# A change to a kernel

A Trainium2 kernel in Tile. Each change is traced through the code before it is run; then its result is given, and at the end why.

## The inputs

From the reference program:

~~~python
D_MODEL = 1024
BATCH = 1
SEQ = 1024
DEPTH = 1
D_MIX = 2 * D_MODEL
D_A = D_MIX // 2
D_B = D_MIX - D_A
A_GROUPS = 8
A_GROUP_DIM = D_A // A_GROUPS
A_CHUNK = 128
B_HEADS = 4
B_DK = D_B // 2 // B_HEADS
B_DV = D_B // B_HEADS
B_GATE_RANK = 16
B_GATE_TAU = 16.0
B_CHUNK = 64
D_IN = 3 * D_A + 2 * B_HEADS * B_DK + 2 * D_B + B_GATE_RANK
EPS = 1e-6
_first_inputs = first_inputs
_narrow_inputs = first_inputs
D_PLE = 256
M_HEADS = 4
M_HEAD_DIM = 128
M_WIDTH = M_HEADS * M_HEAD_DIM
M_CONV = 5
M_CHUNK = 64
N_GATE = 4 * M_HEADS
A_HEADS = 8
A_KV_HEADS = 2
A_HEAD_DIM = 64
A_WIDTH = A_HEADS * A_HEAD_DIM
A_KV_WIDTH = A_KV_HEADS * A_HEAD_DIM
A_GROUP = A_HEADS // A_KV_HEADS
WINDOW = 128
A_BLOCK = 128
MIX_WIDTH = M_WIDTH + A_WIDTH
IN_WIDTH = 4 * M_WIDTH + N_GATE + A_WIDTH + 2 * A_KV_WIDTH
D_FF = ((-(-8 * D_MODEL // 3) + 255) // 256) * 256
ALPHA = (2 * DEPTH) ** 0.25
BETA = (8 * DEPTH) ** -0.25
LN_EPS = 1e-5
MH_EPS = 1e-6
_first_inputs_2 = second_inputs
def setup_inputs(seed=0):
    out = dict(first_inputs(seed))
    for name, value in second_inputs(seed + 1).items():
        if name != "x":
            out[name + "_2"] = value
    for name, value in third_inputs(seed + 2).items():
        if name != "x":
            out[name + "_3"] = value
    return out
def setup_inputs(seed=0):
    import zlib
    import numpy as np
    out = dict(_drawn_inputs(seed))
    spreads = {}
    factors = {}
    for name, (base, spread) in spreads.items():
        noise = np.random.default_rng([zlib.crc32(name.encode()), seed]).standard_normal(out[name].shape)
        drawn = base * np.exp(spread * noise) if base else spread * noise
        out[name] = __import__('jax').numpy.asarray(drawn.astype(out[name].dtype))
    for name, factor in factors.items():
        out[name] = (out[name] * factor).astype(out[name].dtype)
    return out
~~~

## The kernel

This version passes the check below. Parts that the changes do not touch are left out, as marked.

~~~python
import math
from contextlib import ExitStack
import numpy as np
import concourse.bass as bass
import concourse.tile as tile
from concourse import mybir
from concourse.masks import make_identity
F32 = mybir.dt.float32
F32R = mybir.dt.float32r
U32 = mybir.dt.uint32
AF = mybir.ActivationFunctionType
ALU = mybir.AluOpType
AX = mybir.AxisListType
PSUM = bass.MemoryType.PSUM
DRAM = bass.MemoryType.DRAM
S = 1024
D = 1024
P = 128
NT = S // P
KT = D // P
# ... lines 21 to 24 left out
class Core:
    def __init__(self, ctx, tc):
# ... lines 27 to 35 left out
        self.ps_tr = ctx.enter_context(tc.tile_pool(name="ps_tr", bufs=2, space=PSUM))
        self.ps_mx = ctx.enter_context(tc.tile_pool(name="ps_mx", bufs=3, space=PSUM))
        self.ps_pv = ctx.enter_context(tc.tile_pool(name="ps_pv", bufs=1, space=PSUM))
        self.dram = ctx.enter_context(tc.tile_pool(name="scratch", bufs=1, space=DRAM))
# ... lines 40 to 46 left out
    def piece(self, src, n=512, kp=KP, scale=None, pool=None):
# ... lines 48 to 51 left out
        if scale is None:
            nc.scalar.copy(w[:, 1], raw)
# ... lines 54 to 69 left out
    def new_T(self, T=None):
        halves = 2 if T is None else 1
        T = ([], []) if T is None else T
        for _ in range(halves):
# ... lines 74 to 76 left out
    def put_T(self, T, m, src, k0=0, kt=KT):
        nc = self.nc
        hi, lo = T[0][m // 4], T[1][m // 4]
        cs = slice((m % 4) * P, (m % 4) * P + P)
        for j in range(0, kt, 4):
            nk = min(4, kt - j)
            pt = self.ps_tr.tile([P, 4, P], F32, name="pt", tag="tr")
# ... lines 84 to 86 left out
    def part(self, hi, lo, src):
        self.nc.scalar.copy(hi, src)
        self.nc.vector.tensor_sub(lo, src, hi.bitcast(F32))
    def tm_steps(self, T, W, m, ps, c0, n, ks=None, start=True, stop=True, every=3):
        nc = self.nc
        hi, lo = T[0][m // 4], T[1][m // 4]
        cs = slice((m % 4) * P, (m % 4) * P + P)
# ... lines 94 to 128 left out
    def bc_row(self, pool, src, n=D, tag=None, bufs=None):
        t = pool.tile([P, n], F32, name="bc", tag=tag, **({} if bufs is None else {"bufs": bufs}))
        self.nc.sync.dma_start(t, src.to_broadcast([P, n]))
        return t
# ... lines 133 to 144 left out
def chain(*gens):
    for g in gens:
        yield from g
def after(ready, gen):
    while not ready():
        yield 0.0, 2.0
    yield from gen
class Stream:
    def __init__(self, gen, total):
        self.gen, self.total, self.spent, self.ready, self.over = gen, total, 0.0, 0.0, False
        self.base = self.past = 0.0
        self.goal = total
    def far(self):
        return self.base + (1.0 - self.base) * (self.spent - self.past) / self.goal
    def step(self, t, others):
        r = next(self.gen, StopIteration)
        if r is StopIteration:
            self.over = True
            return t
        if r[0] and not self.spent:
            self.base = min([s.far() for s in others if s.spent], default=0.0)
            self.base = min(max(self.base, 0.0), 0.99)
        self.spent += r[0]
        self.ready = t + r[0] + r[1]
        return t + r[0]
def weave(*streams, back=()):
    every = [*streams, *(s for s, _ in back)]
    for s in streams:
        s.goal, s.past, s.base = s.total - s.past, s.spent, 0.0
    for s, share in back:
        s.goal, s.past, s.base = max(share, 0.1), s.spent, 0.0
    for s in every:
        s.ready = 0.0
    t = 0.0
    while any(not s.over for s in streams):
        live = [s for s in every if not s.over]
        ready = [s for s in live if s.ready <= t] or [min(live, key=lambda s: s.ready)]
        s = min(ready, key=Stream.far)
        t = s.step(max(t, s.ready), [x for x in live if x is not s])
def ln_rows(c, x, sums, g, b, junk, eps=1e-5, sums2=None, fast=False):
# ... lines 185 to 187 left out
    if sums.shape[-1] == 2:
        nc.vector.tensor_scalar(nm, sums[:, 0:1], sums[:, 1:2], -1.0 / D, op0=ALU.add, op1=ALU.mult)
    else:
        nc.vector.tensor_scalar_mul(nm, sums, -1.0 / D)
    nc.scalar.activation(junk, x, AF.Square, bias=nm, accum_out=rs)
    nc.vector.tensor_scalar(rs, rs, 1.0 / D, eps, op0=ALU.mult, op1=ALU.add)
# ... lines 194 to 201 left out
def rows_of(c, w, ks, scale):
    out = []
    for x in range(0, len(ks), 2):
        k = ks[x:x + 2]
        at = slice(k[0], k[-1] + 1, max(k[-1] - k[0], 1))
# ... lines 207 to 209 left out
def out_early(c, w, scale, T, mix, runs, x, y, tile_x, tile_y, turned=()):
# ... lines 211 to 218 left out
    for m in range(NT):
        xt = tile_x(m, len(ks) * P)
        f = 0
        for a, b in runs:
            nc.sync.dma_start(xt[:, f:f + (b - a) * P], mix[m][:, a * P:b * P])
# ... lines 224 to 230 left out
    for j in range(2):
        W = rows_of(c, w[j], ks, scale)
        for m in range(NT):
            t = tile_y(m)
            cs = slice(j * 512, (j + 1) * 512)
            nc.sync.dma_start(t, x[m][:, cs])
            ps = c.mm_ps()
            yield from c.tm_steps(T, W, m, ps, 0, 512, ks=ks)
# ... lines 239 to 241 left out
def out_late(c, w, scale, T, ks, y, g, b, acc, T4, junk):
    nc = c.nc
    W = [rows_of(c, w[j], ks, scale) for j in range(2)]
    for m in range(NT):
        nc.sync.dma_start(acc[m], y[m])
        sm = c.small.tile([P, 2], F32, name="sm", tag="ss")
        for j in range(2):
            ps = c.mm_ps()
            yield from c.tm_steps(T, W[j], m, ps, 0, 512, ks=ks)
            a = acc[m][:, j * 512:(j + 1) * 512]
            nc.vector.scalar_tensor_tensor(a, a, 1.0, ps, op0=ALU.mult, op1=ALU.add, accum_out=sm[:, j:j + 1])
        ln_rows(c, acc[m], sm, g, b, junk)
        c.put_T(T4, m, acc[m])
        yield PASS * len(ks), 0.0
def block1(c, i, x1_out):
    nc, tc = c.nc, c.tc
    EPS = 1e-6
    cols, rows = i["cols"], i["rows"]
    with ExitStack() as ctx:
        pc = ctx.enter_context(tc.tile_pool(reuse_waits="tile", name="b1c", bufs=1))
        a_scr = c.dram.tile([NT, P, D], F32, name="a_scr", tag="a_scr")
        b_scr = c.dram.tile([NT, P, D], F32, name="b_scr", tag="b_scr")
        y_scr = c.dram.tile([NT, P, D], F32, name="y1", tag="y1")
        lr = pc.tile([16, S], F32, name="lr")
        with ExitStack() as actx:
            pa = actx.enter_context(tc.tile_pool(reuse_waits="tile", name="b1a", bufs=1))
            av = [pa.tile([P, D], F32, name=f"av{m}", tag=f"av{m}") for m in range(NT)]
            with ExitStack() as sctx:
                ps_ = sctx.enter_context(tc.tile_pool(reuse_waits="tile", name="b1p", bufs=2, side="right"))
                def load(m):
                    xt = ps_.tile([P, D], F32, name="xt", tag="xt", bufs=3)
# ... lines 273 to 275 left out
                preb = c.bc_row(ps_, rows["pre"], tag="pre", bufs=1)
                W = []
                T = c.new_T()
                for m in range(NT):
# ... lines 280 to 283 left out
                    jk = ps_.tile([P, D], F32, name="xs", tag="xs")
                    ss = c.small.tile([P, 1], F32, name="ss", tag="ss")
                    nc.scalar.activation(jk, xs[m], AF.Square, accum_out=ss)
                    nc.vector.tensor_scalar(ss, ss, 1.0 / D, EPS, op0=ALU.mult, op1=ALU.add)
# ... lines 288 to 301 left out
            agb = c.bc_row(pa, rows["a_ln_g"], tag="agb")
            abb = c.bc_row(pa, rows["a_ln_b"], tag="abb")
# ... lines 304 to 311 left out
            for half in range(2):
                ps = c.mm_ps(16)
                c.fm(T, W, half, ps, 0, 16)
                nc.scalar.copy(lr[:, half * 512:(half + 1) * 512], ps)
            nc.gpsimd.affine_select(wraw, wraw, pattern=[[0, 8], [-1, P]], compare_op=ALU.is_ge,
                                    fill=0.0, base=0, channel_multiplier=1)
            for g in range(0, 8, 4):
                pt = c.ps_tr.tile([P, 4, P], F32, name="pt", tag="tr")
                for j in range(4):
                    nc.tensor.transpose(pt[:, j], wraw[:, g + j], c.idn)
                nc.scalar.copy(wsT[:, g:g + 4], pt)
            for m in range(NT):
                st = c.small.tile([P, 2], F32, name="st", tag="st")
                c.ln_stats(av[m], D, st, eps=EPS)
# ... lines 326 to 355 left out
        with ExitStack() as gctx:
            pg = gctx.enter_context(tc.tile_pool(reuse_waits="tile", name="b1g", bufs=2))
# ... lines 358 to 371 left out
            def gates(h):
                t1 = pg.tile([P, S], F32, name="t1", tag="t1", bufs=1)
                t2 = pg.tile([P, S], F32, name="t2", tag="t2", bufs=1)
                for half in range(2):
                    ps = c.mx_ps()
                    sl = slice(half * 512, (half + 1) * 512)
# ... lines 378 to 397 left out
            def project(h, e1, e2, al):
# ... lines 399 to 403 left out
                for half in range(2):
                    sl = slice(half * 512, (half + 1) * 512)
                    tl = slice(half * 4, half * 4 + 4)
                    ps = c.mm_ps()
                    yield from c.fm_steps(T, W, half, ps, 0, P)
# ... lines 409 to 413 left out
                    yield from c.fm_steps(T, W, half, ps, P, P)
# ... lines 415 to 420 left out
            def values(h, W):
                v = pg.tile([P, NT, 256], F32, name="v", tag="v")
                for m in range(NT):
                    ps = c.mm_ps(n=256)
                    yield from c.tm_steps(T, W, m, ps, 256, 256)
                    nc.scalar.copy(v[:, m], ps)
                    yield PASS, 0.0
                return v
            def attend(h, q, qo, k0, ke, v, al):
# ... lines 430 to 439 left out
                for p in range(NT):
                    ts = slice(p * P, (p + 1) * P)
                    t1 = slice(p * P + 64, (p + 1) * P)
# ... lines 443 to 445 left out
                    kt = c.ps_tr.tile([P, 4, P], F32, name="pt", tag="tr")
# ... lines 447 to 451 left out
                    if p < NT - 1:
                        kz = pg.tile([P, P], F32, name="kz", tag="kt")
                        nc.scalar.copy(kz, kt[:, 0])
# ... lines 455 to 479 left out
            def gate_of(h):
                W = c.slab(i["w_bg"][h], n=256, kp=4)
                o = pg.tile([P, NT, 256], F32, name="o", tag="o")
                for m in range(NT):
                    ps = c.mm_ps(n=256)
                    yield from c.tm_steps(T, W, m, ps, 0, 256)
# ... lines 486 to 490 left out
            def heads():
                e = gates(0)
                for h in range(4):
                    if h == 3:
                        yield from gate_of(h)
                    q = yield from project(h, *e)
                    al, e = e[2], gates(h + 1) if h < 3 else None
                    v = yield from values(h, q[4])
                    if h < 3:
                        yield from gate_of(h)
                    ready[h] = (*q[:4], v, al)
            def attends():
                for h in range(4):
                    while h not in ready:
                        yield 0.0, 2.0
                    yield from attend(h, *ready[h])
                gate.clear()
            def part(m):
                xt = pg.tile([P, D], F32, name="xt", tag="q")
                nc.sync.dma_start(xt, b_scr[m])
                c.put_T(Tb, m, xt)
            def first_half():
                nonlocal Tb
                while len(ready) < 4:
                    yield 0.0, 2.0
                Ta = c.new_T()
                for m in range(NT):
                    xt = pg.tile([P, D], F32, name="xt", tag="q")
# ... lines 519 to 521 left out
                for j in range(2):
                    W = c.slab(i["w_out"][j])
                    for m in range(NT):
                        if j and m >= 4:
                            while gate:
# ... lines 527 to 530 left out
                        yield from c.tm_steps(Ta, W, m, ps, 0, 512)
                        y = pg.tile([P, 512], F32, name="y", tag="ke")
                        nc.scalar.copy(y, ps)
                        nc.sync.dma_start(y_scr[m][:, j * 512:(j + 1) * 512], y)
# ... lines 535 to 540 left out
            weave(Stream(heads(), 246), Stream(attends(), 90), Stream(first_half(), 90))
        with ExitStack() as octx:
            po_ = octx.enter_context(tc.tile_pool(reuse_waits="tile", name="b1o", bufs=1, side="right"))
            acc = [po_.tile([P, D], F32, name=f"acc{m}", tag=f"acc{m}") for m in range(NT)]
            postb = c.bc_row(po_, rows["post"], tag="postb")
            def norm(m):
                xt = po_.tile([P, D], F32, name="xt", tag="xt", bufs=2)
                nc.sync.dma_start(xt, i["x"][m])
                jk = po_.tile([P, D], F32, name="xs", tag="xs", bufs=2)
                ss = c.small.tile([P, 1], F32, name="ss", tag="ss")
                nc.scalar.activation(jk, acc[m], AF.Square, accum_out=ss)
                nc.vector.tensor_scalar(ss, ss, 1.0 / D, EPS, op0=ALU.mult, op1=ALU.add)
                c.rsqrt(ss, 1)
                nc.vector.scalar_tensor_tensor(acc[m], acc[m], ss, postb, op0=ALU.mult, op1=ALU.mult)
                nc.vector.tensor_add(acc[m], acc[m], xt)
                nc.sync.dma_start(x1_out[m], acc[m])
            for j in range(2):
                W = c.slab(i["w_out"][j], k0=8, k1=16, scale=bng)
                for m in range(NT):
                    if j == 0:
                        nc.sync.dma_start(acc[m], y_scr[m])
                    if j and m == 4:
                        T2 = c.new_T(([], []))
                    for x in {4: (0, 1), 5: (2,), 6: (3,)}.get(m, ()) if j else ():
                        c.put_T(T2, x, acc[x])
                    ps = c.mm_ps()
                    c.tm(Tb, W, m, ps, 0, 512)
                    a = acc[m][:, j * 512:(j + 1) * 512]
                    nc.vector.tensor_add(a, a, ps)
                    if j:
                        norm(m)
            c.new_T(T2)
            for m in range(4, NT):
# ... lines 574 to 580 stand in the diff
        self.c, self.i, self.T = c, i, T
        nc = c.nc
        cols = i["cols"]
        self.convw = pc.tile([P, 5, 8], F32, name="convw")
        nc.sync.dma_start(self.convw, cols["conv_w_2"])
        self.convb = pc.tile([P, 8], F32, name="convb")
        nc.sync.dma_start(self.convb, cols["conv_b_2"])
        for t in (self.convw.rearrange("p a b -> p (a b)"), self.convb):
            nc.vector.tensor_scalar_mul(t, t, 0.5)
        self.bg = pc.tile([P, 1], F32, name="bg")
        nc.sync.dma_start(self.bg, cols["b_gate_2"])
        self.ca, self.cwi, self.cem, self.cwa = (pc.tile([P, NT, 8], F32, name=n) for n in ("ca", "cwi", "cem", "cwa"))
        self.dec = pc.tile([P, 8, NT], F32, name="dec")
        self.m_scr = c.dram.tile([8, S], F32, name="m_scr", tag="m_scr")
        self.d_scr = c.dram.tile([8, NT], F32, name="d_scr", tag="d_scr")
        self.projected, self.done = {}, {}
    def gates(self, pr):
# ... lines 598 to 606 left out
        for half in range(2):
            ps = c.mm_ps()
            yield from c.fm_steps(self.T, W, half, ps, 0, P)
# ... lines 610 to 653 left out
        for src, dst in ((gi, self.ca), (gf, self.cwa), (rs, self.cwi), (b, self.cem)):
# ... lines 655 to 658 left out
            pt = c.ps_tr.tile([P, NT, 36], F32, name="pt", tag="tr")
# ... lines 660 to 674 left out
    def project(self, h):
# ... lines 676 to 678 left out
        for j in range(2):
            raw = self.raws[j]
            for half in range(2):
                ps = c.mm_ps()
                yield from c.fm_steps(self.T, W, half, ps, j * P, P)
                nc.scalar.copy(raw[:, 2 + half * 512:514 + half * 512], ps)
# ... lines 685 to 697 left out
        for m in range(NT):
            ps = c.mm_ps(n=256)
            yield from c.tm_steps(self.T, W, m, ps, 256, 256)
# ... lines 701 to 704 left out
    def mix(self, h, mix_scr):
# ... lines 706 to 718 left out
        while h not in self.projected:
# ... lines 720 to 722 left out
        hh = pg.tile([P, NT, P], F32, name="hh", tag="hh")
        seen = set()
        def chunk(n):
            ts = slice(n * P, (n + 1) * P)
            ps = c.mx_ps()
            nc.tensor.matmul(ps[:, :P], k[:, ts], q[:, ts], start=True, stop=True)
            pt = c.ps_tr.tile([P, 4, P], F32, name="pt", tag="tr")
# ... lines 730 to 733 left out
            nc.scalar.copy(kT[:, n], pt[:, 0])
        def step(d, n, C):
            r = 4 * d + h
            first = n == (0 if d == 0 else NT - 1)
# ... lines 738 to 744 left out
            if not first:
                nc.tensor.matmul(ps[:, 129:258], q[:, n * P:(n + 1) * P], C, start=True, stop=True)
            Cn = None
            if not last:
                Cn = pg.tile([P, 129], F32, name="C", tag="C", bufs=4)
                if first:
# ... lines 751 to 755 left out
            if first:
                nc.scalar.copy(cb, ps[:, 0:129])
# ... lines 758 to 765 left out
            if n in seen:
                nc.vector.scalar_tensor_tensor(hh[:, n], cb[:, :P], rd, hh[:, n], op0=ALU.mult, op1=ALU.add)
            else:
                nc.vector.tensor_scalar(hh[:, n], cb[:, :P], rd, None, op0=ALU.mult)
# ... lines 770 to 786 left out
        for n in range(NT):
            bn = c.small.tile([P, 6], F32, name="bn1", tag="bn1")
            nc.vector.bn_stats(bn, hh[:, n])
# ... lines 790 to 793 left out
        for n in range(NT):
            nc.vector.tensor_scalar(hh[:, n], hh[:, n], st[:, n, 0:1], rs[:, n:n + 1],
                                    op0=ALU.subtract, op1=ALU.mult)
        nc.vector.scalar_tensor_tensor(hh, to, 1.0, hh, op0=ALU.add, op1=ALU.mult)
        if h < 3:
            nc.sync.dma_start(mix_scr[:, :, h * P:(h + 1) * P].rearrange("m p n -> p m n"), hh)
        self.done[h] = hh
HALF = (slice(0, 64), slice(64, P))
class Window:
    def __init__(self, c, i, T, pool):
# ... lines 804 to 813 left out
        nc.sync.dma_start(self.sink, i["rows"]["attn_sink"].to_broadcast([P, 8]))
        nc.vector.tensor_scalar_mul(self.sink[:, 4:8], self.sink[:, 4:8], 16.0)
        self.projected, self.done, self.ready = set(), set(), False
    def kv(self):
# ... lines 818 to 821 left out
        for half in range(2):
            hs = slice(half * 512, (half + 1) * 512)
            vT = pool.tile([P, 512], F32, name="ao", tag="ao")
            for c0 in (P, 0):
                ps = c.mm_ps()
                yield from c.fm_steps(self.T, W, half, ps, c0, P)
                if c0:
                    nc.scalar.copy(vT, ps)
# ... lines 830 to 834 left out
            pt = c.ps_tr.tile([P, 4, P], F32, name="pt", tag="tr")
# ... lines 836 to 840 left out
    def stream(self, p, att_scr):
# ... lines 842 to 845 left out
        def queries(g):
            ts = slice(g % 2 * 256, g % 2 * 256 + 256)
            ps = c.mx_ps()[:, :256]
            yield from c.fm_steps([[t[g // 2][:, :, ts]] for t in self.T], W, 0, ps, 0, P)
# ... lines 850 to 860 left out
        yield from queries(0)
        yield from queries(1)
# ... lines 863 to 867 left out
        def scores(x):
# ... lines 869 to 871 left out
            b0, b1 = span(n)
            nk, j0 = (b1 - b0) * P, (b0 - n + 1) * P
            ps = c.mx_ps()
            qs, ks = slice(n % 2 * P, n % 2 * P + P), slice(b0 * P, b1 * P)
# ... lines 876 to 887 left out
        def turn(x, s):
            b0, b1 = span(x // 2)
            pt = c.ps_tr.tile([P, 4, P], F32, name="pt", tag="tr")
            for y in range(b1 - b0):
                nc.tensor.transpose(pt[:, y], s[:, y * P:(y + 1) * P], c.idn)
            pT = pool.tile([P, 3, P], F32, name="apT", tag="apT", bufs=2)
            nc.scalar.copy(pT[:, :b1 - b0], pt[:, :b1 - b0])
            return pT
        def weigh(n, pTs):
            b0, b1 = span(n)
# ... lines 898 to 900 left out
            for y in range(b1 - b0):
                for e in (1, 0):
                    me = slice(64 * e, 64 * e + 64)
                    nc.tensor.matmul(pv[me, n % 4], v[:, b0 + y, me], pTs[e][:, y], start=y == 0, stop=y == b1 - b0 - 1)
            if n % 4 == 3:
                o = pool.tile([P, 512], F32, name="ao", tag="ao")
                nc.scalar.copy(o, pv.rearrange("p a b -> p (a b)"))
                nc.sync.dma_start(att_scr[p][:, (n - 3) * P:(n + 1) * P], o)
        A, pTs = None, []
        for x in range(2 * NT + 2):
# ... lines 911 to 917 left out
            if x in (3, 7):
                yield from queries(x // 4 + 2)
        self.done.add(p)
def block2(c, i, T, x1_scr, x3_scr):
    nc, tc = c.nc, c.tc
    cols, rows = i["cols"], i["rows"]
    mix_scr = c.dram.tile([NT, P, D], F32, name="mix_scr", tag="mix_scr")
    att_scr = c.dram.tile([4, P, S], F32, name="att_scr", tag="att_scr")
    y_scr = c.dram.tile([NT, P, D], F32, name="y2", tag="y2")
    e_scr = c.dram.tile([NT, P, D], F32, name="e2", tag="e2")
    def ple(pool):
        T = ([], [])
        for half in range(2):
            raw = pool.tile([P, 2, 512], F32, name="praw", tag="e", bufs=2)
            nc.sync.dma_start(raw, i["pT_2"][:, :, half * 512:(half + 1) * 512])
            for t, n in zip(T, ("ph", "pl")):
                t.append(pool.tile([P, 2, 512], F32R, name=n, tag=f"{n}{half}"))
            c.part(T[0][half], T[1][half], raw)
        W = [c.slab(i["w2_ple_proj"][j], k0=0, k1=2) for j in range(2)]
        for m in range(NT):
            e = pool.tile([P, D], F32, name="e", tag="e", bufs=2)
            for j in range(2):
                ps = c.mx_ps()
                yield from c.tm_steps(T, W[j], m, ps, 0, 512)
                nc.scalar.copy(e[:, j * 512:(j + 1) * 512], ps)
                yield 2 * PASS, 0.0
            nc.sync.dma_start(e_scr[m], e)
    def pool(stack, name, side="left", bufs=1):
        return stack.enter_context(tc.tile_pool(reuse_waits="tile", name=name, bufs=bufs, side=side))
    with ExitStack() as ctx:
        mng = pool(ctx, "m_n").tile([P, 8], F32, name="mng")
# ... lines 949 to 962 stand in the diff
            heads = Stream(after(lambda: win.ready, chain(*(win.stream(p, att_scr) for p in range(4)))), 130)
            with ExitStack() as rctx:
                weave(Stream(lstm.gates(pool(rctx, "m_r", "right")), 12), Stream(win.kv(), 22), back=[(heads, 20)])
            c.pool_lo = True
            pg = pool(mctx, "m_g", "right")
            lstm.setup(pg)
            def out_gated():
                nonlocal T3
                while not (len(win.projected) == 4 and len(lstm.projected) == 4
                           and {0, 1, 2} <= lstm.done.keys() and len(win.done) == 4):
                    yield 0.0, 2.0
                T3 = c.new_T()
                yield from out_early(c, i["w2_out"], mng, T3, mix_scr, ((0, 3),), x1_scr, y_scr,
                                     lambda m, n: pg.tile([P, n], F32, name="xt", tag=f"raw{m % 2}"),
# ... lines 977 to 983 stand in the diff
                    nc.tensor.transpose(pt[:, x], lstm.done[3][:, 4 * half + x], c.idn)
                c.part(T3[0][half][:, 3], T3[1][half][:, 3], pt.rearrange("p a b -> p (a b)"))
        c.pool_lo = False
# ... lines 987 to 999 stand in the diff
                W = c.slab(i["w2_ffn_in"][g])
                hid = ([], [])
                for half in range(2):
                    hh = pf.tile([P, 2, 512], F32R, name="hh", tag=f"hh{half}")
                    hl = pf.tile([P, 2, 512], F32R, name="hl", tag=f"hl{half}")
                    for f in range(2):
                        pg = c.any_ps()
                        c.fm(T4, W, half, pg, f * P, P)
                        sg = pf.tile([P, 512], F32, name="sg", tag="sg")
                        nc.scalar.activation(sg, pg, AF.Silu)
                        pu = c.any_ps()
                        c.fm(T4, W, half, pu, 256 + f * P, P)
                        nc.vector.tensor_mul(sg, sg, pu)
                        nc.scalar.copy(hh[:, f], sg)
                        nc.vector.tensor_sub(hl[:, f], sg, hh[:, f].bitcast(F32))
                    hid[0].append(hh)
                    hid[1].append(hl)
                return hid
            def down(g, hid):
                W = [c.slab(i["w2_ffn_out"][j], k0=2 * g, k1=2 * g + 2) for j in range(2)]
                for m in range(NT):
                    for j in range(2):
                        ps = c.any_ps()
                        c.tm(hid, W[j], m, ps, 0, 512)
                        a = acc[m][:, j * 512:(j + 1) * 512]
# ... lines 1025 to 1033 left out
        with ExitStack() as lctx:
            pl = lctx.enter_context(tc.tile_pool(reuse_waits="tile", name="b2l", bufs=1))
# ... lines 1036 to 1038 left out
            for m in range(NT):
                if m == 4:
                    T5 = c.new_T(([], []))
                for x in {4: (0, 1), 5: (2,), 6: (3,)}.get(m, ()):
                    c.put_T(T5, x, acc[x])
                sm = c.small.tile([P, 2], F32, name="sm", tag="ss")
                for j in range(2):
                    cs = slice(j * 512, (j + 1) * 512)
# ... lines 1047 to 1049 left out
                    c.tm(T4, W[j], m, ps, 0, 512)
                    tg = pl.tile([P, 512], F32, name="tg", tag="tg", bufs=2)
                    nc.scalar.activation(tg, ps, AF.Tanh, scale=0.5)
                    nc.vector.scalar_tensor_tensor(tg, tg, 1.0, e, op0=ALU.add, op1=ALU.mult)
                    a = acc[m][:, cs]
                    nc.vector.scalar_tensor_tensor(a, tg, 0.5, a, op0=ALU.mult, op1=ALU.add,
                                                   accum_out=sm[:, j:j + 1])
                if m == 0:
                    rb = {r: c.bc_row(pl, rows[r], tag=r) for r in ("ln2_g_2", "ln2_b_2", "ln_in_g_3", "ln_in_b_3")}
                    junk = pl.tile([P, D], F32, name="junk")
                s2 = c.small.tile([P, 1], F32, name="sm1", tag="ss")
                ln_rows(c, acc[m], sm, rb["ln2_g_2"], rb["ln2_b_2"], junk, sums2=s2)
                ln_rows(c, acc[m], s2, rb["ln_in_g_3"], rb["ln_in_b_3"], junk, fast=True)
                nc.sync.dma_start(x3_scr[m], acc[m])
            c.new_T(T5)
            for m in range(4, NT):
# ... lines 1066 to 1071 stand in the diff
        self.c, self.i, self.T = c, i, T
        nc = c.nc
        self.projected = set()
        self.done = {}
        self.rec_s = c.dram.tile([4, NT, P, 3 * P], F32, name="rec_s", tag="rec_s")
        self.rec_d = c.dram.tile([2, 4, NT, P, 3 * P], F32, name="rec_d", tag="rec_d")
        self.z_scr = c.dram.tile([NT, P, 512], F32, name="z_scr", tag="z_scr")
        self.g_scr = c.dram.tile([8, S], F32, name="g_scr", tag="g_scr")
        self.l_scr = c.dram.tile([8, 16], F32, name="l_scr", tag="l_scr")
        self.rq = pc.tile([P, 4, NT], F32, name="rq")
        self.convw = pc.tile([P, 5, 12], F32, name="convw3")
        nc.sync.dma_start(self.convw, i["cols"]["conv_w_3"])
        nc.vector.tensor_scalar_mul(self.convw, self.convw, 0.5)
        self.ones = pc.tile([P, 1], F32, name="ones")
        nc.vector.memset(self.ones, 1.0)
        self.gl = pc.tile([P, 8, 16], F32, name="gl")
        self.cols = {n: pc.tile([P, NT, 8], F32, name="c_" + n, tag="c_" + n)
                     for n in ("gc", "ngc", "b", "nb", "be", "kd", "eg")}
        self.gated = False
    def gates(self, pr):
        c, nc = self.c, self.c.nc
        R = 36
        alog = pr.tile([P, 1], F32, name="alog")
        nc.sync.dma_start(alog, self.i["cols"]["a_log_3"])
        dtb = pr.tile([P, 1], F32, name="dtb")
        nc.sync.dma_start(dtb, self.i["cols"]["dt_bias_3"])
        nc.scalar.activation(alog, alog, AF.Exp)
        nc.vector.tensor_scalar_mul(alog, alog, -1.0)
        W = c.slab(self.i["w3_ab"], n=P, kp=8)
        ga = pr.tile([R, S], F32, name="ga")
        gb = pr.tile([R, S], F32, name="gb")
        t1 = pr.tile([R, S], F32, name="t1")
        rs = pr.tile([R, S], F32, name="rs")
        nc.gpsimd.memset(ga, 0.0)
        nc.gpsimd.memset(gb, 0.0)
        for half in range(2):
            ps = c.mx_ps()
            yield from c.fm_steps(self.T, W, half, ps, 0, P)
# ... lines 1110 to 1145 left out
        for src, dst in ((gc, "gc"), (gb, "b"), (be, "be"), (rs, "eg"), (t1, "kd")):
# ... lines 1147 to 1152 left out
            pt = c.ps_tr.tile([P, NT, 36], F32, name="pt", tag="tr")
            for n in range(NT):
                nc.tensor.transpose(pt[:, n], tt[:, n * P:(n + 1) * P], c.idn[:R, :R])
            for d in range(2):
                ds_, ps_ = slice(4 * d, 4 * d + 4), slice(32 * d, 32 * d + 4)
# ... lines 1158 to 1162 left out
    def zslab(self, stage):
        c, nc = self.c, self.c.nc
        W = c.slab(self.i["w3_z"])
        for m in range(NT):
            ps = c.mm_ps()
            yield from c.tm_steps(self.T, W, m, ps, 0, 512)
            z = stage.tile([P, 512], F32, name="z", tag="nGr")
# ... lines 1170 to 1191 left out
    def stage1(self, h, pool, raws):
# ... lines 1193 to 1196 left out
        for j, half in (*order, (2, 0), (2, 1)):
            raw = raws[(3 * h + j) % len(raws)]
            ps = c.mm_ps()
            yield from c.fm_steps(T, W, half, ps, j * P, P)
            nc.scalar.copy(raw[:, 2 + half * 512:514 + half * 512], ps)
# ... lines 1202 to 1230 left out
        while not self.gated:
            yield 0.0, 2.0
        def decays(m):
            gr = pool.tile([P, 2, 2 * P], F32, name="gr", tag="gr")
            ts = slice(m * P, (m + 2) * P)
# ... lines 1236 to 1246 left out
        for m4 in range(0, NT, 4):
            gms = [decays(m4)]
            pv = c.ps_tr.tile([P, 4, P], F32, name="pt", tag="tr")
# ... lines 1250 to 1252 left out
            nc.scalar.copy(vt, pv)
            nc.sync.dma_start(self.rec_s[h, m4:m4 + 4][:, :, 2 * P:].rearrange("m p n -> p m n"), vt)
            pt = c.ps_tr.tile([P, 4, P], F32, name="pt", tag="tr")
# ... lines 1256 to 1261 left out
            pt = c.ps_tr.tile([P, 4, P], F32, name="pt", tag="tr")
# ... lines 1263 to 1265 left out
            nc.scalar.copy(kf, pt)
# ... lines 1267 to 1285 left out
    def invert(self, b, pool):
        c, nc = self.c, self.c.nc
        X = pool.tile([P, 32, 32], F32, name="iX", tag="iX")
        pr = pool.tile([P, 16 * 31], F32, name="ip", tag="ip")
        where = [(d, hh, k, ((d * 2 + hh) * 4 + k) * 8) for d in range(2) for hh in range(2) for k in range(4)]
        for d, hh, k, p0 in where:
            nc.sync.dma_start(X[p0:p0 + 8], self.rec_d[d, 2 * b + hh][:, 32 * k:32 * k + 32,
                                                                     P + 32 * k:P + 32 * k + 32])
        nc.gpsimd.affine_select(X, X, pattern=[[1, 32], [-1, 32]], compare_op=ALU.is_gt, fill=0.0, base=0,
                                channel_multiplier=0)
        nc.gpsimd.memset(X.rearrange("p a b -> p (a b)")[:, 0:1024:33], 1.0)
        for r in range(1, 32):
            row = pool.tile([P, 32], F32, name="irow", tag="irow", bufs=2)
            nc.vector.tensor_copy(row[:, 0:r], X[:, r, 0:r])
            for c0 in range(0, r, 16):
                n = min(16, r - c0)
                v = pr[:, :n * (r - c0)].rearrange("p (a b) -> p a b", a=n)
                nc.vector.tensor_mul(v, X[:, c0:r, c0:c0 + n].rearrange("p j c -> p c j"),
                                     row[:, None, c0:r].to_broadcast([P, n, r - c0]))
                nc.vector.tensor_reduce(X[:, r, c0:c0 + n], v, axis=AX.X, op=ALU.add)
            if r % 4 == 0:
                yield 0.0, 5.0
# ... lines 1308 to 1327 stand in the diff
            nc.sync.dma_start(rs_[:, 64:], self.rec_s[h, m])
            xl = pool.tile([P, 3, P], F32, name="xl", tag="xl", bufs=8)
            nc.sync.dma_start(xl.rearrange("p a b -> p (a b)"), self.rec_d[d, h, m])
            return m, rs_, xl
        def prep(m, rs_, xl):
            X, L, k, v = xl[:, 0], xl[:, 1], rs_[:, 192:320], rs_[:, 320:448]
            XT = pool.tile([P, P], F32, name="XT", tag="XT", bufs=4)
            nc.vector.transpose(XT, X)
# ... lines 1336 to 1358 stand in the diff
            nc.tensor.matmul(pt[:, P:2 * P], k, F, start=True, stop=True)
            if d == 0:
                nc.scalar.copy(v, pt[:, 0:P])
            else:
                nc.scalar.activation(v, pt[:, 0:P], AF.Copy, scale=cl["b"][:, m, r:r + 1])
            nc.vector.tensor_copy(rs_[:, 0:384].rearrange("p (a b) -> p a b", b=192)[:, :, 0:64],
                                  pt[:, P:2 * P].rearrange("p (a b) -> p a b", b=64))
            yield 0.43
        nxt = load(0)
        O = O(h)
        yield 0.0, 3.0
        for cost in prep(*nxt):
            yield cost, 1.0
        for n in range(NT):
# ... lines 1373 to 1378 left out
            for x in range(2):
                j = x if d == 0 else 1 - x
                me, ot = slice(64 * j, 64 * j + 64), slice(64 - 64 * j, 128 - 64 * j)
# ... lines 1382 to 1410 left out
        done(h)
    def scans(self, hs, pool, mix_scr):
# ... lines 1413 to 1418 left out
        def done(h):
# ... lines 1420 to 1427 left out
            jk = pool.tile([P, P], F32, name="gjk", tag="XT", bufs=4)
# ... lines 1429 to 1439 left out
            self.done[h] = o
            if h < 2:
                nc.sync.dma_start(mix_scr[:, :, h * P:(h + 1) * P].rearrange("m p n -> p m n"), o)
        return [(self.scan(h, d, pool, out, seen, done), 13.6) for h in hs for d in range(2)]
class Na:
    def __init__(self, c, i, T, pc):
        self.c, self.i, self.T = c, i, T
        nc = c.nc
        self.projected, self.done = set(), {}
# ... lines 1449 to 1453 left out
    def vslab(self, pool, tag):
        c, nc = self.c, self.c.nc
        W = c.slab(self.i["w3_nav"])
        for m in range(NT):
# ... lines 1458 to 1460 left out
            yield from c.tm_steps(self.T, W, m, ps, 0, 512)
            nc.scalar.copy(v[:, m % 2], ps)
# ... lines 1463 to 1465 left out
    def stream(self, p, pool, mix_scr):
# ... lines 1467 to 1470 left out
        for half in range(2):
            sl = slice(half * 512, half * 512 + 512)
            ps = c.mm_ps()
            yield from c.fm_steps(T, W, half, ps, 0, P)
# ... lines 1475 to 1478 left out
            yield from c.fm_steps(T, W, half, ps, P, P)
            nc.scalar.copy(k[:, sl], ps)
# ... lines 1481 to 1523 left out
        def turn(s, nk):
            pt = c.ps_tr.tile([P, 4, P], F32, name="pt", tag="tr")
# ... lines 1526 to 1529 left out
            if nk == 384:
                nc.scalar.copy(pT, pt[:, 0:3])
            else:
                nc.scalar.copy(pT[:, 0:2], pt[:, 0:2])
                nc.scalar.copy(pT[:96, 2], pt[:96, 2])
            return pT, nk
        def weigh(i, pT, nk):
# ... lines 1537 to 1549 left out
            nc.scalar.copy(oe, pv.rearrange("p (a b) -> p a b", b=64))
# ... lines 1551 to 1568 left out
        self.done[p] = o
        for half in range(2 if p < 3 else 0):
            for j in range(4):
                dst = mix_scr.rearrange("m p n -> (m p) n").rearrange("(a c) n -> a c n", c=64)
                nc.sync.dma_start(dst[8 * half:8 * half + 8, 16 * j:16 * j + 16, 512 + p * P:512 + (p + 1) * P],
                                  o[:, half * 4 + j].rearrange("p a b -> p (a b)"))
def block3(c, i, T, x3_scr, out):
    nc, tc = c.nc, c.tc
    cols, rows = i["cols"], i["rows"]
    mix_scr = c.dram.tile([NT, P, D], F32, name="mix3", tag="mix3")
    y_scr = c.dram.tile([NT, P, D], F32, name="y3", tag="y3")
    with ExitStack() as ctx:
        pc = ctx.enter_context(tc.tile_pool(reuse_waits="tile", name="b3c", bufs=1))
        ng = pc.tile([P, 8], F32, name="ng")
        nc.sync.dma_start(ng, cols["mixnorm_3"])
        gdn = Gdn(c, i, T, pc)
        na = Na(c, i, T, pc)
        def pool(stack, name, side):
            return stack.enter_context(tc.tile_pool(reuse_waits="tile", name=name, bufs=1, side=side))
        with ExitStack() as gctx:
            p1 = pool(gctx, "g1", "right")
# ... lines 1590 to 1595 left out
            gdn.masks(p1)
            first = Stream(gdn.stage1(0, p1, raws), 36)
            with ExitStack() as rctx:
                gates = Stream(gdn.gates(pool(rctx, "g_r", "left")), 12)
                values = Stream(after(lambda: 0 in gdn.projected, na.vslab(p1, "gm")), 41)
                weave(gates, back=[(first, 30), (values, 20)])
            gdn.clear(p1)
            pi = pool(ctx, "gi", "left")
            pn = pool(ctx, "na", "left")
            weave(first, values)
            staged = set()
            c.pool_lo = True
            def stages():
                for h in (1, 2, 3):
                    yield from gdn.stage1(h, p1, raws)
                    staged.add(h)
# ... lines 1612 to 1618 stand in the diff
        T3 = None
        def out_gated():
            nonlocal T3
            while 3 not in na.projected or not {0, 1} <= gdn.done.keys() or 2 not in na.done:
                yield 0.0, 2.0
            T3 = c.new_T()
            yield from out_early(c, i["w3_out"], ng, T3, mix_scr, ((0, 2), (4, 7)), x3_scr, y_scr,
                                 lambda m, n: pi.tile([P, n], F32, name="xt", tag="iX"),
                                 lambda m: pi.tile([P, 512], F32, name="y", tag=("iX", "ip")[m % 2]))
        weave(*[Stream(chain(x, y), n + k) for (x, n), (y, k) in scans], Stream(gdn.invert(1, pi), 1),
              Stream(gdn.zgen, 100),
              Stream(chain(*(na.stream(p, pn, mix_scr) for p in (2, 3))), 85), Stream(out_gated(), 56))
        c.pool_lo = False
        for h in (2, 3):
            for half in range(2):
                pt = c.ps_tr.tile([P, 4, P], F32, name="pt", tag="tr")
                for x in range(4):
                    nc.tensor.transpose(pt[:, x], gdn.done[h][:, 4 * half + x], c.idn)
                c.part(T3[0][half][:, h], T3[1][half][:, h], pt.rearrange("p a b -> p (a b)"))
        for half in range(2):
            pt = c.ps_tr.tile([P, 4, 8, 16], F32, name="pt", tag="tr")
            for j in range(4):
                nc.tensor.transpose(pt[:, j].rearrange("p a b -> p (a b)"),
                                    na.done[3][:, half * 4 + j].rearrange("p a b -> p (a b)"), c.idn)
            hi, lo = (t[half][:, 7].rearrange("p (r j c) -> p j r c", j=4, c=16) for t in T3)
            c.part(hi, lo, pt)
    with ExitStack() as ctx:
        po = ctx.enter_context(tc.tile_pool(reuse_waits="tile", name="b3o", bufs=1))
        acc = [po.tile([P, D], F32, name=f"acc{m}", tag=f"acc{m}") for m in range(NT)]
        T4 = c.new_T()
        with ExitStack() as wctx:
            stage = wctx.enter_context(tc.tile_pool(reuse_waits="tile", name="b3s", bufs=1))
            g1 = c.bc_row(stage, rows["ln1_g_3"], tag="g1")
            b1 = c.bc_row(stage, rows["ln1_b_3"], tag="b1")
            run(out_late(c, i["w3_out"], ng, T3, (2, 3, 7), y_scr, g1, b1, acc, T4,
                     stage.tile([P, D], F32, name="junk")))
        pf = ctx.enter_context(tc.tile_pool(reuse_waits="tile", name="b3f", bufs=2))
        b1c = pf.tile([P, 32], F32, name="b1c", bufs=1)
        nc.sync.dma_start(b1c, cols["b1_3"])
        def up(g):
            W = c.slab(i["w3_1"][g], n=256, kp=4)
            hid = ([], [])
            for half in range(2):
                hh = pf.tile([P, 2, 512], F32R, name="hh", tag=f"hh{half}")
                hl = pf.tile([P, 2, 512], F32R, name="hl", tag=f"hl{half}")
                for f in range(2):
                    ps = c.any_ps()
                    c.fm(T4, W, half, ps, f * P, P)
                    r = pf.tile([P, 512], F32, name="r", tag="r")
                    F = 2 * g + f
                    nc.scalar.activation(r, ps, AF.Relu, bias=b1c[:, F:F + 1])
                    nc.scalar.activation(r, r, AF.Square)
                    nc.scalar.copy(hh[:, f], r)
                    nc.vector.tensor_sub(hl[:, f], r, hh[:, f].bitcast(F32))
                hid[0].append(hh)
                hid[1].append(hl)
            return hid
        b2b = c.bc_row(pf, rows["b2_3"], tag="b2b", bufs=1)
        g2 = c.bc_row(pf, rows["ln2_g_3"], tag="g2", bufs=1)
        junk = pf.tile([P, D], F32, name="junk", bufs=1)
        l2 = c.bc_row(pf, rows["ln2_b_3"], tag="l2", bufs=1)
        def down(g, hid):
            W = [c.slab(i["w3_2"][j], k0=2 * g, k1=2 * g + 2) for j in range(2)]
            for m in range(NT):
                if g == 1:
                    nc.gpsimd.tensor_add(acc[m], acc[m], b2b)
                if g == NFF3 - 1:
                    sm = c.small.tile([P, 2], F32, name="sm", tag="ss")
                for j in range(2):
                    ps = c.any_ps()
                    c.tm(hid, W[j], m, ps, 0, 512)
                    a = acc[m][:, j * 512:(j + 1) * 512]
# ... lines 1691 to 1697 left out
                if g == NFF3 - 1:
                    ln_rows(c, acc[m], sm, g2, l2, junk)
                    nc.sync.dma_start(out[m], acc[m])
# ... lines 1701 to 1728 left out
def _layout(a):
    cat = np.concatenate
    o = {}
    o["x"] = a["x"].reshape(NT, P, D)
# ... lines 1733 to 1756 left out
    o["w2_out"] = _pack(cat([w[:512]] + [w[512 + 64 * h:576 + 64 * h] for h in PAIRS]), 512)
# ... lines 1758 to 1768 left out
    for n in ("ln1_g_2", "ln1_b_2", "ln2_g_2", "ln2_b_2", "ln1_g_3", "ln1_b_3", "ln2_g_3", "ln2_b_3", "b2_3"):
# ... lines 1770 to 1793 left out
def layers(tc, ins, out):
    i = dict(ins)
    i["cols"] = {k[2:]: v for k, v in ins.items() if k.startswith("c_")}
    i["rows"] = {k[2:]: v for k, v in ins.items() if k.startswith("r_")}
    with ExitStack() as ctx:
        c = Core(ctx, tc)
        x1 = c.dram.tile([NT, P, D], F32, name="x1_scr", tag="x1_scr")
        x3 = c.dram.tile([NT, P, D], F32, name="x3_scr", tag="x3_scr")
# ... lines 1802 to 1804 left out
def kernel(**inputs):
    import concourse.bacc as bacc
    from concourse.bass_utils import run_bass_kernel_spmd
# ... lines 1808 to 1811 left out
    out = nc.dram_tensor("out_0", (NT, P, D), F32, kind="ExternalOutput").ap()
# ... lines 1813 to 1815 left out
    return np.asarray(r.results[0]["out_0"]).reshape(1, S, D)
~~~

## The check

Each version is built for the chip and then run in the instruction-level simulator with its race detector on. The run must end, and the outputs must be finite and agree with the reference within bounds. A version can fail by a data race, a semaphore race, a deadlock, NaN or inf, wrong values, a read of memory that it has not written, or a refusal by the build. The simulator fills memory that was never written with NaN and refuses most reads of bytes that still belong to an earlier tile. Tile gives a tile its slot at its first write; tiles of one tag take their slots in the order in which the code first writes them, while other ready work may be reordered; a deadlock over slots is found when the kernel is built. The race detector takes semaphore waits and drains, with what follows from them, as order. Queue order serves between TensorE's matmuls and transposes, except in the row-tile case below; on another engine it does not order a compute instruction's write after an earlier compute instruction's read, whatever the distance. It also counts as data races, when nothing orders them, two engines on one PSUM bank and 32-partition quadrant, reads included; two matmuls from different row tiles of one tiling mode into one bank and quadrant; and two Pool instructions in which different Q7 cores both read or both write the same 16 partitions, the cores being counted from each operand's start partition. A wait on an engine's compute instruction covers its earlier compute instructions. Most reads of SBUF or PSUM bytes last written under another tensor's name are refused, padding included.

## Change 1, to the kernel above

~~~diff
--- before.py
+++ after.py
@@ -574,7 +574,6 @@
                 c.put_T(T2, m, acc[m])
     return T2
 NFF2 = 11
-SH = 10
 PAIRS = (0, 4, 1, 5, 2, 6, 3, 7)
 class Lstm:
     def __init__(self, c, i, T, pc):
@@ -949,14 +948,8 @@
         nc.gpsimd.memset(mng[:, 4:8], 1.0)
         nc.sync.dma_start(mng[:, 0:4], cols["mlstm_norm_g_2"])
         T3 = None
-        lctx, ectx = ExitStack(), ExitStack()
+        lctx = ExitStack()
         lstm = Lstm(c, i, T, pool(lctx, "m_c"))
-        def embed():
-            while len(win.done) < 4:
-                yield 0.0, 2.0
-            wctx.close()
-            yield from ple(pool(ectx, "b2p"))
-        embeds = Stream(embed(), 21)
         with ExitStack() as mctx:
             wctx = ExitStack()
             win = Window(c, i, T, pool(wctx, "w_a"))
@@ -977,7 +970,9 @@
                                      lambda m: pg.tile([P, 512], F32, name="y", tag=f"raw{m % 2}"),
                                      [(4 + p, att_scr[p]) for p in range(4)])
             weave(Stream(chain(*(lstm.project(h) for h in range(4))), 164),
-                  Stream(chain(*(lstm.mix(h, mix_scr) for h in range(4))), 60), heads, Stream(out_gated(), 78), back=[(embeds, SH)])
+                  Stream(chain(*(lstm.mix(h, mix_scr) for h in range(4))), 60), heads, Stream(out_gated(), 78))
+            wctx.close()
+            embeds = ple(pool(lctx, "b2p"))
             for half in range(2):
                 pt = c.ps_tr.tile([P, 4, P], F32, name="pt", tag="tr")
                 for x in range(4):
@@ -987,13 +982,12 @@
         po = pool(ctx, "b2o", "right")
         acc = [po.tile([P, D], F32, name=f"acc{m}", tag=f"acc{m}") for m in range(NT)]
         T4 = c.new_T()
-        with lctx, ectx:
-            with ExitStack() as sctx:
-                stage = pool(sctx, "b2s")
-                g1 = c.bc_row(stage, rows["ln1_g_2"], tag="g1")
-                b1 = c.bc_row(stage, rows["ln1_b_2"], tag="b1")
-                weave(Stream(out_late(c, i["w2_out"], mng, T3, (3,), y_scr, g1, b1, acc, T4,
-                                      stage.tile([P, D], F32, name="junk")), 11), embeds)
+        with lctx:
+            stage = pool(lctx, "b2s")
+            g1 = c.bc_row(stage, rows["ln1_g_2"], tag="g1")
+            b1 = c.bc_row(stage, rows["ln1_b_2"], tag="b1")
+            weave(Stream(out_late(c, i["w2_out"], mng, T3, (3,), y_scr, g1, b1, acc, T4,
+                                  stage.tile([P, D], F32, name="junk")), 11), Stream(embeds, 21))
         with ExitStack() as fctx:
             pf = fctx.enter_context(tc.tile_pool(reuse_waits="tile", name="b2f", bufs=2))
             def up(g):
@@ -1066,6 +1060,7 @@
                 c.put_T(T5, m, acc[m])
     return T5
 NFF3 = 16
+PB = 4
 NA_SPAN = (0, 8, 24, 32)
 class Gdn:
     def __init__(self, c, i, T, pc):
@@ -1308,20 +1303,11 @@
         for d, hh, k, p0 in where:
             nc.sync.dma_start(self.rec_d[d, 2 * b + hh][:, 32 * k:32 * k + 32, 32 * k:32 * k + 32], X[p0:p0 + 8])
         yield 0.0, 0.0
-    def consts3(self, pool):
-        nc = self.c.nc
-        self.Pz = {}
-        for d in range(2):
-            for hh in range(2):
-                t = self.Pz[d, hh] = pool.tile([P, P], F32, name=f"Pz{d}{hh}")
-                nc.gpsimd.memset(t, 0.0)
     def scan(self, h, d, pool, O, seen, done):
         c, nc = self.c, self.c.nc
         cl = self.cols
         r = 4 * d + h
         St = None
-        def halves(t, o):
-            return t.rearrange("p (a b) -> p a b", b=64)[:, :, o:o + 32]
         def load(n):
             m = n if d == 0 else NT - 1 - n
             rs_ = pool.tile([P, 448], F32, name="rs3", tag="rs3", bufs=8)
@@ -1336,23 +1322,24 @@
             if d == 0:
                 nc.gpsimd.tensor_scalar_mul(v, v, cl["b"][:, m, r:r + 1])
             yield 0.0
-            pP = c.ps_tr.tile([P, 512], F32, name="pt", tag="tr")[:, :64]
-            nc.tensor.matmul(pP, L, halves(XT, 32), start=True, stop=True)
-            Pm = self.Pz[d, h % 2]
-            for b in (slice(0, P),) if d else (slice(0, 32), slice(64, 96)):
-                nc.scalar.copy(halves(Pm, 32)[b], pP[b].rearrange("p (a b) -> p a b", b=32))
+            first, second = ([slice(o + 64 * b, o + 64 * b + 32) for b in range(2)] for o in (0, 32))
+            pP = c.ps_tr.tile([P, 512], F32, name="pt", tag="tr")[:32, :64].rearrange("p (a b) -> p a b", b=32)
+            for b in range(2):
+                nc.tensor.matmul(pP[:, b], L[second[b], first[b]], XT[second[b], second[b]], start=True, stop=True)
+            Pm = pool.tile([96, 32], F32, name="Pm", tag="Pm", bufs=PB)
+            for b in range(2):
+                nc.scalar.copy(Pm[first[b]], pP[:, b])
             kd = L
             (nc.scalar.mul if d else nc.gpsimd.tensor_scalar_mul)(kd, k, cl["kd"][:, m, r:r + 1])
             nc.scalar.activation(k, k, AF.Copy, scale=cl["be"][:, m, r:r + 1])
             yield 0.11
-            pZ = c.ps_tr.tile([P, 512], F32, name="pt", tag="tr")[:, :64]
-            if d == 0:
-                nc.tensor.matmul(pZ, X, halves(Pm, 32), start=True, stop=True)
-                F, o = XT, 32
-            else:
-                nc.tensor.matmul(pZ, Pm, halves(X, 0), start=True, stop=True)
-                F, o = X, 0
-            nc.vector.tensor_add(halves(F, o), halves(F, o), pZ.rearrange("p (a b) -> p a b", b=32))
+            pZ = c.ps_tr.tile([P, 512], F32, name="pt", tag="tr")[:32, :64].rearrange("p (a b) -> p a b", b=32)
+            F = X if d else XT
+            for b in range(2):
+                x = X[first[b], first[b]]
+                nc.tensor.matmul(pZ[:, b], Pm[first[b]] if d else x, x if d else Pm[first[b]], start=True, stop=True)
+            for b in range(2):
+                nc.vector.tensor_copy(F[second[b], first[b]] if d else F[first[b], second[b]], pZ[:, b])
             yield 0.11
             pt = c.ps_tr.tile([P, 512], F32, name="pt", tag="tr")
             nc.tensor.matmul(pt[:, 0:P], F, v, start=True, stop=True)
@@ -1612,7 +1599,6 @@
             weave(Stream(stages(), 110), Stream(after(lambda: 1 in staged, gdn.invert(0, pi)), 1),
                   Stream(chain(*(na.stream(p, pn, mix_scr) for p in (0, 1))), 85))
         p3 = pool(ctx, "g3", "right")
-        gdn.consts3(p3)
         gdn.zpool = pi
         gdn.zgen = gdn.zslab(pn)
         scans = zip(gdn.scans((0, 1), p3, mix_scr), gdn.scans((2, 3), p3, mix_scr))
~~~

### Trace

1. The hunks in order.
- `SH = 10` is removed.
- `embed()`, `ectx` and the `embeds` Stream are removed. Pools `w_a` and `b2p` are touched.
- `back=[(embeds, SH)]` leaves the weave. `wctx.close()` and `embeds = ple(pool(lctx, "b2p"))` now follow it.
- `b2s` moves onto `lctx`, and `Stream(embeds, 21)` is woven with `out_late`.
- `PB = 4` is added.
- `consts3` (four zeroed `Pz` tiles) and `halves` are removed.
- `prep`, first half: `pP` becomes `[:32, :64]` of a `ps_tr` tile with two 32×32 matmuls. `Pm` is a new `[96, 32]` tile, tag `Pm`, `bufs=4`.
- `prep`, second half: `pZ` likewise, with two matmuls and two `tensor_copy` into `F`.
- The call `gdn.consts3(p3)` is removed.

2. Pools in block2. Does `wctx.close()` come after the last use of `w_a`? `heads` is a foreground stream of the weave, and the weave returns only when all foreground streams are over, so `win.done` holds 4 entries by then. Left side: `m_n`, `m_c`, `w_a`; `w_a` closes, `b2p` opens on `lctx`, later `b2s` on `lctx`. `with lctx:` closes `b2s`, `b2p`, `m_c` in reverse order of opening, as in the old nesting. `m_g` and `b2o` are on the right. The set of live pools is unchanged.

3. `ple` is a generator, so its body first runs in the weave with `out_late`. There `Stream(embeds, 21)` is foreground and runs to its end before `lctx` closes, so all eight `e_scr[m]` stores are traced before block `b2l`. It now runs wholly with `c.pool_lo = False`; the lines reading that flag are left out. Its two `c.slab` calls now always fall while `out_late` holds its `rows_of` weights. The slot count of that weight pool is left out, so a slot deadlock can be neither shown nor excluded here.

4. Slices in `prep`. For `o = 0`: `first = [0:32, 64:96]`. For `o = 32`: `second = [32:64, 96:128]`. `pP` is partitions 0 to 31, fp32 columns 0 to 63 of a `[P, 512]` fp32 tile. That tile is 2048 bytes a partition, exactly one bank. `pP[:, 0]` is bytes 0 to 127, `pP[:, 1]` bytes 128 to 255, both in quadrant 0.

5. The `pP` matmuls, run by hand.
- b = 0: `lhsT = L[32:64, 0:32]`, `rhs = XT[32:64, 32:64]`, K = 32, M = 32, N = 32. Operands start at partition 32, output at partition 0.
- b = 1: `lhsT = L[96:128, 64:96]`, `rhs = XT[96:128, 96:128]`. Operands start at partition 96, output at partition 0.
The Trainium skill, TensorE: Matmul & The Clock Gate, states that the row of the tile position follows the SBUF start partition of the operands and the column follows the PSUM start partition of the output, at 0, 32, 64 or 96. The positions are (32, 0) and (96, 0): legal, the same 32×32 tiling, two different row tiles.

6. Are those two writes ordered? They are neighbours on TensorE with nothing traced between them, into the same tile `pP` at disjoint columns. The second reads nothing the first writes. Any wait it carries is for its inputs or the slot: VectorE's `nc.vector.transpose(XT, X)` and the load of `xl`, none of which follows from the first matmul. Tile serializes same-bank accesses of two different engines, but gives two TensorE instructions queue order only. The check does not accept queue order across row tiles of one tiling mode in one bank and quadrant. The Trainium skill, PSUM — Partial Sum Buffer, states that different row tiles may not access one bank at the same time, that software must synchronise them, and that such a pair in one bank and quadrant gave error 1004 at 4 or more fp32 columns; here each writes 32. The old line was a single matmul with K = 128 over all partitions, so the pair did not exist. Finding: a PSUM bank conflict in bank × quadrant 0, first reached at `prep(*nxt)` of the first scan, and again on every later `prep` of all eight scans.

7. The `pZ` matmuls. b = 0 uses `Pm[0:32]` and `X[0:32, 0:32]`, row tile 0. b = 1 uses `Pm[64:96]` and `X[64:96, 64:96]`, row tile 64. Both write partitions 0 to 31 of one new `tr` tile. The b = 1 matmul waits for the ScalarE copy into `Pm[64:96]`, which follows from `pP`, not from the b = 0 matmul of `pZ`. This is the same conflict a second time, later than step 6.

8. Written-bits. Each matmul has `start=True, stop=True`. The second clears bits over bank × quadrant 0 but leaves data, and nothing accumulates afterwards, so `pP[:, 0]` stays readable.

9. `Pm`. ScalarE writes `Pm[0:32]` and `Pm[64:96]`; only those ranges are read, so unwritten partitions 32 to 63 are never touched. The b = 1 copy reads PSUM partitions 0 to 31 and writes SBUF from partition 64, and the `tensor_copy` for `d = 1` reads from 0 and writes from 32 and 96. The Trainium skill does not say that a single-input copy of 32 partitions between quadrant starts is refused. Space is 4 × 128 bytes against 4 × 512 bytes freed. `scans = zip(...)` chains 8 scans into 4 streams, each holding one `Pm` across `yield 0.11`; four slots cover four streams.

10. Values. With `out = lhsT.T @ rhs`, `P_b = L[second, first]ᵀ · XT[second, second]`, the block that the old copy kept for `d = 0` at rows `first[b]`. For `d = 0`, `pZ[:, b] = X11ᵀ · P_b` goes to `XT[first, second]`, the old target. For `d = 1`, `P_bᵀ · X11` goes to `X[second, first]`, as before. The old code added where the new one copies; these agree when the off-diagonal blocks of `X` are zero. `invert` stores only diagonal 32×32 blocks, and `gdn.clear(p1)` is left out, so that is not shown. The overwrite `kd = L` is on another engine than the matmuls reading `L`, in one tile, and Tile orders it.

11. Weighing. The row-tile pair of step 6 rests on printed lines, holds on every schedule and is met at the first `prep`; step 7 repeats it. No printed operand breaks a stated rule, though a refusal of the partition-shifted copies or of the row-96 matmul remains possible. The slot question of step 3 comes earlier but rests on unseen lines. The forecast is a data race in PSUM between the two `pP` matmuls.

Verdict before the run: it fails with a data race (chance of passing: 6 in 100).

### Result

The version failed with a data race.

~~~text
PsumBankConflict: PSUM bank conflict (core 0): PE WRITE(pt_21064) and the earlier PE WRITE(pt_21064) both use PSUM bank 2, partitions 0-31, and nothing orders them: the earlier instruction is PE instruction #12587 and engine PE is only synchronized with PE instructions through #12570. PSUM collision: two Tensor Engine matmuls from different row tiles (stationary operands at SBUF partitions 32 and 96, tiling mode 32x32) write the same PSUM bank quadrant (partitions 0-31 and 0-31) without ordering. The PE array runs different row tiles of one tiling mode concurrently; on trn2 this is NRT error 1004 (PSUM_COLLISION) at 4 or more fp32 columns per matmul and silently wrong sums at 1-2 columns.
Prior Instruction I-21065 :  PE Matmult wait:S[DVE_49]>=2460 out=[dt.float32@pt_21064_set:[[512, 32], [1, 32]]] in=[dt.float32@XT_21045_set+4128:[[128, 32], [1, 32]], dt.float32@xl_20941_set+12416:[[384, 32], [1, 32]]] start_tensor_calc=True stop_tensor_calc=True tile_size=(32, 32) tile_position=(32, 0) 
Current Instruction I-21066 :  PE Matmult out=[dt.float32@pt_21064_set+32:[[512, 32], [1, 32]]] in=[dt.float32@XT_21045_set+12384:[[128, 32], [1, 32]], dt.float32@xl_20941_set+37056:[[384, 32], [1, 32]]] start_tensor_calc=True stop_tensor_calc=True tile_size=(32, 32) tile_position=(96, 0)  update:S[PE_49]+=10
~~~

## Trying a fix

Step 6 found this: I-21065 at tile_position (32, 0) and I-21066 at (96, 0) both write pt_21064, bank 2, partitions 0-31, PE being synchronized only through #12570. The repair must give each row tile its own PSUM tile, also for the `pZ` pair of step 7.

~~~diff
--- before.py
+++ after.py
@@ -1324,21 +1324,19 @@
             yield 0.0
             first, second = ([slice(o + 64 * b, o + 64 * b + 32) for b in range(2)] for o in (0, 32))
-            pP = c.ps_tr.tile([P, 512], F32, name="pt", tag="tr")[:32, :64].rearrange("p (a b) -> p a b", b=32)
-            for b in range(2):
-                nc.tensor.matmul(pP[:, b], L[second[b], first[b]], XT[second[b], second[b]], start=True, stop=True)
             Pm = pool.tile([96, 32], F32, name="Pm", tag="Pm", bufs=PB)
             for b in range(2):
-                nc.scalar.copy(Pm[first[b]], pP[:, b])
+                pP = c.ps_tr.tile([P, 512], F32, name="pt", tag="tr")[:32, :32]
+                nc.tensor.matmul(pP, L[second[b], first[b]], XT[second[b], second[b]], start=True, stop=True)
+                nc.scalar.copy(Pm[first[b]], pP)
             kd = L
             (nc.scalar.mul if d else nc.gpsimd.tensor_scalar_mul)(kd, k, cl["kd"][:, m, r:r + 1])
             nc.scalar.activation(k, k, AF.Copy, scale=cl["be"][:, m, r:r + 1])
             yield 0.11
-            pZ = c.ps_tr.tile([P, 512], F32, name="pt", tag="tr")[:32, :64].rearrange("p (a b) -> p a b", b=32)
             F = X if d else XT
             for b in range(2):
                 x = X[first[b], first[b]]
-                nc.tensor.matmul(pZ[:, b], Pm[first[b]] if d else x, x if d else Pm[first[b]], start=True, stop=True)
-            for b in range(2):
-                nc.vector.tensor_copy(F[second[b], first[b]] if d else F[first[b], second[b]], pZ[:, b])
+                pZ = c.ps_tr.tile([P, 512], F32, name="pt", tag="tr")[:32, :32]
+                nc.tensor.matmul(pZ, Pm[first[b]] if d else x, x if d else Pm[first[b]], start=True, stop=True)
+                nc.vector.tensor_copy(F[second[b], first[b]] if d else F[first[b], second[b]], pZ)
             yield 0.11
             pt = c.ps_tr.tile([P, 512], F32, name="pt", tag="tr")
~~~

Each matmul now fills its own 2048-byte tile, and a bank is written again only after the copy that emptied it. Each tile is copied out before the next is requested, so the two `tr` slots suffice and PSUM does not grow. The extra tiles add slot waits. The failing version was already built, which clears the slot question of step 3; the copy in place of the add could still show wrong values if the off-diagonal blocks are not zero. Chance of passing: 87 in 100.

The patched version passed the check.

The pass confirms that separate PSUM tiles remove the conflict (not run on a chip) and that `tensor_copy` into `F` gives values within bounds. It cures the fault. "The repair must give each row tile its own PSUM tile" is too strong: a wait between the two matmuls would also serve. The patch gives up the shared tile: a `prep` takes five `tr` tiles, not three. "Each matmul now fills its own 2048-byte tile" is not exact: each has its own tile but writes only 128 bytes a partition of it, on partitions 0 to 31. The `pZ` hunk was not tested alone.

## Why change 1 failed

The Trainium skill, PSUM — Partial Sum Buffer, has the deciding rule: different row tiles may not use one bank at once, and software must order them. Before the change, `pP` and `pZ` each took one matmul with K = 128, so neither tile had a pair. At 32 fp32 columns per matmul, the page's error 1004 applies, so a chip would be harmed too.

The trace in hindsight. The forecast was right, and steps 5 and 6 decided it. The build accepted the row-96 matmul and the partition-shifted copies, and found no slot deadlock, which settles the doubts of steps 3, 9 and 11. Steps 3 and 10 rested on left-out lines. Step 2's "The set of live pools is unchanged" is false for part of the weave that held `back=[(embeds, SH)]`: the old `embed()` could close `w_a` and open `b2p` there once `win.done` held four entries, while the new code does both only after that weave. This played no part in the failure. The patched version keeps the block2 order and the `tensor_copy` into `F` and passes, so neither doubt turned into a failure in the simulator. The `pZ` conflict of step 7 was never reported by a run: the failing run stopped at `pP`, and the patched version mends both.

To carry over. When one K = 128 matmul is split into matmuls on partition slices, list each one's operand start partition, tiling mode and output bank and quadrant: different row tiles of one tiling mode may write one bank and quadrant only with a wait or an explicit drain between them; otherwise give them different banks or quadrants, for example by separate PSUM tiles.
